# A change to a kernel

A Trainium2 kernel in raw Bass. Each change is traced through the code before it is run; then its result is given, and at the end why.

## The inputs

From the reference program:

~~~python
D_MODEL = 1024
BATCH = 1
SEQ = 256
DEPTH = 1
GRID_W = 64
CTX_LEN = 256
CHUNK = 64
GLA_HEADS = 4
GLA_DK = 64
GLA_DV = 128
GLA_GATE_RANK = 16
GLA_GATE_TAU = 16.0
RET_HEADS = 4
RET_DK = 128
RET_DV = 128
RET_GAMMA_EXP0 = 5
ROPE_BASE = 10000.0
N_EXPERTS = 16
EC_CAPACITY_FACTOR = 2
EXPERT_FF = 1408
N_ADA = 6
EPS = 1e-6
GLA_QK = GLA_HEADS * GLA_DK
GLA_V = GLA_HEADS * GLA_DV
RET_QK = RET_HEADS * RET_DK
RET_V = RET_HEADS * RET_DV
MIX_WIDTH = GLA_V + RET_V
IN_WIDTHS = (GLA_QK, GLA_QK, GLA_V, 2 * GLA_GATE_RANK, GLA_V, RET_QK, RET_QK, RET_V, RET_V)
IN_WIDTH = sum(IN_WIDTHS)
IN_SPLIT_POINTS = tuple(int(p) for p in np.cumsum(IN_WIDTHS)[:-1])
F32 = jnp.float32
DEPTH_2 = 2
D_MIX = D_MODEL
N_MIXERS = 4
GROUP_W = D_MIX // N_MIXERS
N_PARTS = 10
D_IN = N_PARTS * GROUP_W
CONV_A_K = 31
DIFF_HEADS = 4
DIFF_DQK = GROUP_W // (2 * DIFF_HEADS)
DIFF_DV = 2 * DIFF_DQK
ROPE_HALF = DIFF_DQK // 2
Q_BLOCK = 128
CHUNK_2 = 128
SG_GROUPS = 4
CONV_D_K = 3
def setup_inputs(seed=0):
    out = dict(first_inputs(seed))
    for name, value in second_inputs(seed + 1).items():
        if name != "x":
            out[name + "_2"] = value
    return out
def setup_inputs(seed=0):
    import zlib
    import numpy as np
    out = dict(_drawn_inputs(seed))
    spreads = {}
    factors = {'norm1_w': 4.676,
     'gla_gate_b': 5.121,
     'gla_norm_w': 8.0,
     'ret_norm_w': 7.799,
     'norm2_w': 5.976,
     'conv_a_b_2': 8.0,
     'ln_a_g_2': 7.263,
     'ln_a_b_2': 64.0,
     'lam_q1_2': 4.025,
     'lam_k1_2': 5.82,
     'lam_q2_2': 8.0,
     'lam_k2_2': 8.0,
     'subln_g_2': 7.027,
     'sg_ln_g_2': 7.622,
     'sg_ln_b_2': 64.0,
     'sg_b_2': 7.55,
     'norm2_g_2': 3.54}
    for name, (base, spread) in spreads.items():
        noise = np.random.default_rng([zlib.crc32(name.encode()), seed]).standard_normal(out[name].shape)
        drawn = base * np.exp(spread * noise) if base else spread * noise
        out[name] = jnp.asarray(drawn.astype(out[name].dtype))
    for name, factor in factors.items():
        out[name] = (out[name] * factor).astype(out[name].dtype)
    return out
~~~

## The kernel

This version passes the check below. Parts that the changes do not touch are left out, as marked.

~~~python
from contextlib import ExitStack
import numpy as np
import concourse.bass as bass
from concourse import mybir
F32 = mybir.dt.float32
F32R = mybir.dt.float32r
ACT = mybir.ActivationFunctionType
ALU = mybir.AluOpType
AX = mybir.AxisListType
P = 128
T = 256
N2 = 2 * T
D = 1024
KT = D // P
# ... lines 15 to 20 left out
E, CAP, FF = 16, 32, 1408
FT = FF // P
FQ = FF // 4
GW = 256
# ... lines 25 to 55 left out
    same = (j // CH) == (i // CH)
# ... lines 57 to 97 left out
def build(nc, ap, out):
    with ExitStack() as ctx:
        TOTAL = 53003
        big = ctx.enter_context(nc.sbuf_tensor("big", [P, TOTAL], F32))
# ... lines 102 to 104 left out
        def S(name):
            if name not in sems:
                sems[name] = ctx.enter_context(nc.semaphore(name))
            return sems[name]
# ... lines 109 to 115 left out
        def view(off, *dims, parts=slice(0, P)):
            n = 1
            for d in dims:
                n *= d
            a = big[parts, off:off + n]
            if len(dims) == 2:
                a = a.rearrange("p (a b) -> p a b", a=dims[0])
            if len(dims) == 3:
                a = a.rearrange("p (a b c) -> p a b c", a=dims[0], b=dims[1])
            if len(dims) == 4:
                a = a.rearrange("p (a b c d) -> p a b c d", a=dims[0], b=dims[1], c=dims[2])
            return a
# ... lines 128 to 195 left out
        RING = 4
        B3, b3_end = offsets([
            ("xeT", KT * E * CAP), ("gs", FQ), ("gu", FQ), ("hx", FT * CAP), ("ye", 256), ("bcs", 512), ("selg", T),
            ("pa", 512), ("ring", RING * 1024)], 6 * MSLOT)
# ... lines 200 to 203 left out
        def b3(name, *dims, parts=slice(0, P)):
            return view((B3 if name in B3 else B3R)[name][0], *dims, parts=parts)
# ... lines 206 to 217 left out
        B4, b4_end = offsets([
            ("qf", 512), ("uf", 512), ("sv", 512), ("bg", 512), ("tg", 512), ("tc", 512), ("glu", 2 * GLU_W),
            ("cx", 2 * CX_W), ("E", 2048), ("WT", 1024), ("s4", 64), ("ada2", 2 * KT * 256)], ARENA2)
# ... lines 221 to 232 left out
        ada2 = [view(B4["ada2"][0] + n * KT * 256, KT, 256) for n in range(2)]
# ... lines 234 to 251 left out
        def ring_unit(v, k):
            return view(B3["ring"][0] + v % RING * 1024, k, 1024 // k)
        C_SQ1, C_PROJ, C_ATT, C_LN, C_OUT, C_SQ2, C_MLP = 0, 5, 25, 45, 50, 66, 72
        C_STEPS = C_MLP + 128
        C_ORDER = [0, 1, 2, 3, 8, 9, 10, 11, 12, 13, 4, 5, 6, 7, 14, 15, 16, 17, 18, 19]
        C_TILES = [("A", "gate", 0), ("A", "gate", 1), ("D", "val", 0), ("D", "val", 1), ("A", "q", 0), ("A", "q", 1),
# ... lines 258 to 264 left out
        def c_proj_at(step):
            return (step - C_PROJ) // 2, (step - C_PROJ) % 2
# ... lines 267 to 269 left out
        C_MLP_ORDER = [("up", 0)] + [x for r in range(7) for x in (("up", r + 1), ("down", r))] + [("down", 7)]
        def c_mlp_at(step):
            n = step - C_MLP
            kind, r = C_MLP_ORDER[n // 8]
            return kind, r, n % 8 // 2, n % 2
        def c_tile_end(n):
            return max(v for v in range(20) if C_UNIT_TILE[v] == n)
        def c_tile_ready(n):
            return S("c_used"), c_tile_end(n) + 1
        C_TILE_AT = {C_PROJ + 2 * c_tile_end(n) + 1: n for n in range(len(C_TILES))}
        def c_mlp_ready(kind, r, u):
            return S("c_used"), 28 + 4 * C_MLP_ORDER.index((kind, r)) + u + 1
        def c_steps_at(t):
            a, b = (C_STEPS * min(x, 188) // 188 for x in (t, t + 1))
            return range(a, b)
# ... lines 285 to 380 left out
            def emptied(self, n):
                o = self.owner[n]
                return S("tile_out_" + o), sum(1 for x in self.owner[:n + 1] if x == o)
        NORMS = [(0, 0, N2), (1, 1, T), (None, 2, T), (2, 3, T), (3, 5, T), (4, 4, N2), (5, 6, T), (None, 7, T)]
        SPLIT_NORM = {0: 0, 3: 1, 4: 2, 5: 3, 6: 4}
        H_SPLIT_AT = {0: 0, 3: KT, 4: 3 * KT, 5: 4 * KT, 6: 6 * KT}
        def proj2_tiles(layer):
            nf, nk = T, (T, N2)[layer]
            def fm(col, m, owner, dst, func, n=nf):
                return (P, n, False, col + m * P, None, owner, dst, func)
            out = [[fm(256, m, "A", tg[:, m, 0:nf], "sigmoid") for m in range(2)]
                   + [fm(0, m, "D", glu[:, m, 0:nf // T, 15:15 + T], ("times", tg[:, m, 0:nf], m)) for m in range(2)],
                   [fm(0, m, "A", tc[:, m, 0:nf], None) for m in range(2)]
                   + [fm(256, m, "D", cx[:, m, 0:nf // T, 1:1 + T], ("times", tc[:, m, 0:nf], m)) for m in range(2)],
                   [fm(0, m, "A", qf[:, m, 0:nf], None) for m in range(2)]
                   + [fm(256, m, "A", kf[:, m, 0:nk], None, nk) for m in range(2)],
                   [(P, nk, True, 0, None, "A", vt[:, m * nk // T:(m + 1) * nk // T, :], None) for m in range(2)]
                   + [fm(256, m, "A", uf[:, m, 0:nf], "gelu") for m in range(2)],
                   [(P, nf, True, 0, None, "A", sv[:, m * nf // T:(m + 1) * nf // T, :], "gelu") for m in range(2)]
                   + [fm(256, m, "A", bgf[:, m, 0:nf], None) for m in range(2)]]
            return out
        sq_out, ROLLED = view(B4["E"][0], KT, T), {4: "out", 5: "h", 6: "out", 7: "h"}
        PROJ2_AT, OUT2_AT, at = [], [], PROJ1_END[-1] + KT
        for l_ in range(2):
            PROJ2_AT.append(at)
            at += sum(len(g) for g in proj2_tiles(l_))
            OUT2_AT.append(at)
            at += KT
        def attn_units(layer):
            return [(0, qt, hh) for qt in range(2) for hh in range(4)]
        UNIT_AT = [8, 16]
        ADA_AT_UNIT = [[0, 1], [2], [3, 4], [5], [6, 7], [8], [9, 10], [11]]
        def n_a(groups):
            return sum(t[5] == "A" for g in groups for t in g)
        def n_d(groups):
            return sum(t[5] == "D" for g in groups for t in g)
        D_TILES_AFTER_OUT = [n_d(proj1_tiles()) + 1 + KT + sum(n_d(proj2_tiles(x)) + KT for x in range(l_ + 1))
                             for l_ in range(2)]
        A_TILES_BEFORE = [n_a(proj1_tiles()), n_a(proj1_tiles()) + n_a(proj2_tiles(0))]
        ADA_FIRST = 4
        ADA_LATER = [(0, j) for j in range(ADA_FIRST, 12)] + [(1, j) for j in range(12)]
        ADA_ROUNDS = [ADA_LATER[a:a + 3] for a in range(0, len(ADA_LATER), 3)]
        ADA_BEFORE = [2, 1, 1]
        def ring_free(ring, r):
            return 1 + ADA_BEFORE[ring] + r
        def credit(eng, names):
            for name in names:
                eng.sem_inc(S(name), 1)
        block = ctx.enter_context(nc.Block())
        @block.sync
        def _(sp):
            used = [0] * NSLOT
            freed = [(S(f"slot_free{c}"), 5) if c < 3 else None for c in range(NSLOT)]
            def load(s, dst, src, freed_by):
                if freed[s] is not None:
                    sp.wait_ge(*freed[s])
                sp.dma_start(dst, src).then_inc(S(f"slot_full{s}"), 16)
                used[s] += 1
                freed[s] = freed_by
            sp.dma_start(big[:, PERS + names2["c0"][0]:PERS + names2["c0"][0] + C0_N], ap["c0"]).then_inc(S("first_in"), 16)
            sp.dma_start(big[:, PERS + names2["v0"][0]:PERS + names2["v0"][0] + V0_N], ap["v0"]).then_inc(S("first_in"), 16)
            sp.dma_start(resid[:, :, 0:T], ap["xT"]).then_inc(S("tokens_in"), 16)
            sp.dma_start(resid[:, :, T:N2], ap["ctxT"]).then_inc(S("tokens_in"), 16)
            for c in range(3):
                freed[c] = None
            for j in range(ADA_FIRST):
                c = j % 3
                load(c, slot(c, KT, 512), ap["w_ada"][j], (S(f"slot_free{c}"), j // 3 + 2))
            for n in range(len(PROJ1)):
                load(n % 2, slot(n % 2, KT, 512), ap["w_in"][n],
                     (S("w_lo_ready"), 4 * (n + 1) + LEAD))
            freed[2] = (S("tile_in"), PROJ1_END[-1])
            for r, chunks in enumerate(ADA_ROUNDS):
                for q, (l_, j) in enumerate(chunks):
                    c = (1 + q) % 3
                    load(c, slot(c, KT, 512), ap["w_ada"][j] if l_ == 0 else ap["ada_w_2"][l_ - 1, j],
                         (S(f"slot_free{c}"), ring_free(c, r) + 1))
            for n in range(2):
                load((n + 1) % 3, slot((n + 1) % 3, KT, 512), ap["w_out"][n],
                     (S("tile_in"), PROJ1_END[-1] + 4 * (n + 1)))
# ... lines 461 to 466 stand in the diff
                    sp.wait_ge(S("moe_used"), n - 5)
                if q < 8:
                    dst, src = moe_slot(n % 6, 2, FF), wg[i, q] if q < 4 else wu[i, q - 4]
                else:
# ... lines 471 to 476 stand in the diff
                for q in range(7):
                    load(q % 3, slot(q % 3, KT, 512),
                         ap["w_in_2"][layer, q] if q < 5 else ap["w_out_2"][layer, q - 5],
                         (S("w_lo_ready"), split_no(layer, 4 * (q + 1)) + LEAD))
                mlp_loads.append(used[:4])
                for s in range(3):
                    sp.wait_ge(*freed[s])
                sp.wait_ge(S("mix2_ready"), layer + 1)
                b = split_no(layer, 28)
                w1, w2 = ap["mlp_w1_2"][layer], ap["mlp_w2_2"][layer]
                with sp.Fori(0, 4) as i:
                    for c in range(2):
                        sp.wait_ge(S("w_lo_ready"), b + 16 * i + 4 * c + 4)
                        sp.dma_start(slot(c, KT, 512), w1[i * 2 + c]).then_inc(S(f"slot_full{c}"), 16)
                    for c in range(2):
                        sp.wait_ge(S("w_lo_ready"), b + 16 * i + 4 * c + 12)
                        sp.dma_start(slot(MLP_SLOT[2 + c], 4, D), w2[i * 2 + c]).then_inc(S(f"slot_full{2 + c}"), 16)
                for c in range(2):
                    used[c] += 4
                    used[2 + c] += 4
                for s in range(3):
                    freed[s] = (S("w_lo_ready"), b + 64 + 4 * s + 4)
            sp.wait_ge(S("final"), 1)
            sp.dma_start(out, resid[:, :, 0:T]).then_inc(S("stored"), 16)
            sp.wait_ge(S("stored"), 16)
        @block.gpsimd
        def _(pool):
            pool.wait_ge(S("slot_free0"), 3)
            pool.dma_start(wgz, ap["wgz"]).then_inc(S("gate_in"), 16)
            pool.dma_start(gw[0:33, :], ap["gw"]).then_inc(S("gate_in"), 16)
            pool.dma_start(big[:, PERS + names2["cR"][0]:PERS + names2["cR"][0] + C1_N], ap["c1"]).then_inc(S("c1_in"), 16)
            pool.dma_start(wr, ap["wr"]).then_inc(S("c1_in"), 16)
            pool.wait_ge(S("la_lg_wk"), 1)
            pool.dma_start(resid[:, :, T:N2], ap["ctx2T"]).then_inc(S("second_in"), 16)
            pool.wait_ge(S("mix1_ready"), 1)
            at = PERS + names2["cR"][0]
            pool.dma_start(big[:, at:at + C2_N], ap["c2"]).then_inc(S("second_in"), 16)
# ... lines 514 to 536 stand in the diff
            tiles = Tiles()
            credit(pe, [f"slot_free{s}" for s in range(3)] + [f"ada_cols{c}" for c in range(3)] + ["h1_ps0", "h1_ps1"])
            for c in range(2):
                pe.sem_inc(S(f"y_ps{c}"), 9)
            def mm(o, l, r, start=True, stop=True):
                return nc.tensor.matmul(o, l, r, start=start, stop=stop)
            def take(s):
                pe.wait_ge(S(f"slot_full{s}"), 16 * (used[s] + 1))
            def ada_chunk(c, ring, before, b, block, banks):
                pe.wait_ge(S(f"slot_full{ring}"), b)
                pe.wait_ge(S(f"ada_part{c}"), before + 1)
                for kk in range(2):
                    for g in range(4):
                        k = 2 * g + kk
                        m = mm(PB[banks[c]][32 * g:32 * g + 32, :], csil[:, block, k, :],
                               slot(ring, KT, 512)[:, k, :], kk == 0, kk == 1)
                m.then_inc(S(f"slot_free{ring}"), 1)
            def ada_columns(c, before, first_row, banks):
                pe.wait_ge(S(f"ada_part{c}"), before + 2)
                for q in range(4):
                    m = mm(PB[banks[3]][:, bass.ds(first_row + 2 * q, 2)], part[:, c, q * P:(q + 1) * P], sel2)
                m.then_inc(S(f"ada_cols{c}"), 1)
            def ada_first(j):
                c = j % 3
                ada_chunk(c, c, j // 3, 16 * (used[c] + 1), 0, (0, 1, 2, 7))
                used[c] += 1
                ada_columns(c, j // 3, 8 * j, (0, 1, 2, 7))
            def ada_round(r):
                banks = (0, 1, 2, 3)
                chunks = ADA_ROUNDS[r]
                for c, (l_, j) in enumerate(chunks):
                    ring = (1 + c) % 3
                    ada_chunk(c, ring, ADA_BEFORE[c] + r, 16 * (used[ring] + 1), min(l_, 1), banks)
                    used[ring] += 1
                    if c:
                        ada_columns(c - 1, ADA_BEFORE[c - 1] + r, 96 * chunks[c - 1][0] + 8 * chunks[c - 1][1], banks)
                c = len(chunks) - 1
                ada_columns(c, ADA_BEFORE[c] + r, 96 * chunks[c][0] + 8 * chunks[c][1], banks)
            def norm(k, n):
                pe.wait_ge(S("sq_sum"), k + 1)
                sq = sq_out if ROLLED.get(k) == "out" else h
                for tt in range(n // P):
                    m = mm(PB[4][:, 2 * tt:2 * tt + 2], sq[:, 0, tt * P:(tt + 1) * P], ones[:, 0:2])
                m.then_inc(S("ss"), 1)
                pe.wait_ge(S("diag"), k + 1)
                mm(PB[4][:, 0:n], ones, rs[:, 0:n]).then_inc(S("rstd_ps"), 1)
            def bank_free(n):
                if n >= 4:
                    s, v = tiles.emptied(n - 4)
                    pe.wait_ge(s, v)
            def project(spec, weights, src):
                M, N, _, col, _, owner, _, _ = spec
                n = tiles.add(owner)
                bank_free(n)
                for k in range(KT):
                    m = mm(PB[n % 4][0:M, 0:N], weights[:, k, col:col + P], src[:, k, 0:N], k == 0, k == KT - 1)
                m.then_inc(S("tile_in"), 1)
                return m
            def split_product(o, st, mv, first, last):
                mm(o, st[0], mv[0], first, False)
                mm(o, st[1], mv[0], False, False)
                return mm(o, st[0], mv[1], False, last)
            pe.wait_ge(S("first_in"), 32)
            pe.wait_ge(S("silu_c"), 2)
            for j in range(ADA_FIRST - 1):
                ada_first(j)
            norm(0, N2)
            ada_first(ADA_FIRST - 1)
            for c in range(2):
                used[c] += (4, 3)[c]
            pe.wait_ge(S("gate_in"), 32)
            for p, pair in enumerate(proj1_pairs()):
                pe.wait_ge(S("w_lo_ready"), 2 * p + 2 + LEAD)
                for x, (_, N, tt, col, owner, _, _) in enumerate(pair):
                    t = tiles.add(owner)
                    bank_free(t)
                    for y in range(1 if tt is None else 2):
                        for k in range(KT):
                            if p == 0 and x == 0:
                                pe.wait_ge(S("h_split"), k + 1)
# ... lines 617 to 738 left out
            for n, src in enumerate((rq, rk)):
                for half in range(2):
# ... lines 741 to 743 left out
                    m = mm(PB[b], c1("rot1", P), src[:, 2 * half:2 * half + 2, :])
# ... lines 745 to 823 left out
            for k in range(KT):
                if k >= 4:
                    pe.wait_ge(S("xeT_out"), k - 3)
# ... lines 827 to 829 left out
            pe.wait_ge(S("xeT_out"), KT)
# ... lines 831 to 870 left out
            def ring_take(v):
                pe.wait_ge(S(f"ring_full{v % RING}"), 16 * (v // RING + 1))
# ... lines 873 to 876 left out
            def c_project(v, half):
                t = C_UNIT_TILE[v]
                j = C_ORDER[v]
# ... lines 880 to 884 left out
                if j not in PAIRS:
# ... lines 886 to 889 left out
                    if half:
                        m.then_inc(S("c_used"), 1)
# ... lines 892 to 899 left out
                if x:
                    m.then_inc(S("c_used"), 1)
# ... lines 902 to 924 left out
            def ctx_step(step):
                if step in (C_SQ1 + 1, C_SQ2 + 1):
                    pe.wait_ge(S("c_sq"), 2 * (1 + (step > C_PROJ)))
                    c_norm_sum()
                if C_PROJ <= step < C_PROJ + 40:
                    if step == C_PROJ:
# ... lines 931 to 944 left out
                if C_ATT <= step < C_PROJ + 40:
# ... lines 946 to 969 left out
                if C_OUT <= step < C_OUT + 16:
                    dt, half = (step - C_OUT) // 2, (step - C_OUT) % 2
                    if step == C_OUT:
# ... lines 973 to 980 left out
                    if half:
                        m.then_inc(S("c_used"), 1)
                if step >= C_MLP:
                    kind, r, u, half = c_mlp_at(step)
                    v = 28 + (step - C_MLP) // 2
                    if step == C_MLP:
# ... lines 987 to 989 left out
                    if kind == "up":
# ... lines 991 to 1002 left out
                            m = mm(PB[2 + n % 2][:, half * T:(half + 1) * T], ring_unit(v, 4)[:, q, half * P:(half + 1) * P],
                                   c_h1[:, r % 2, q, :], q == 0, q == 3)
                    if half:
                        m.then_inc(S("c_used"), 1)
            for i in range(E):
                for q in range(12):
                    expert_step(i, q)
                    for step in c_steps_at(12 * i + q):
                        ctx_step(step)
            pe.wait_ge(S("ye_out"), E)
            pe.wait_ge(S("selg_ready"), E)
            scatter(E - 1, 0)
            pe.wait_ge(S("acc_done"), 2 * E - 1)
            scatter(E - 1, 1)
            pe.wait_ge(S("acc_done"), 2 * E)
            norm(2, T)
            for layer in range(2):
                nf = T
                k0 = 3 + 2 * layer
                norm(k0, NORMS[k0][2])
                def layer_norm_sums(r):
                    pe.wait_ge(S("ln_in"), 2 * layer + r + 3)
                    for m_ in range(2):
                        src = acca if r == 0 else ln_sq
                        m = mm(PB[6][:, 0:nf], ones, src[:, m_, 0:nf], m_ == 0, m_ == 1)
                    m.then_inc(S("ln_ps"), 1)
                def w_parts(n, k, kts=KT, m=0):
                    return tuple(w_split(t, n, kts)[:, k, m * P:(m + 1) * P] for t in (w_hi, w_lo))
                def unit_product(j, n, tok_major, owner, h_before):
                    t = tiles.add(owner)
                    bank_free(t)
                    pe.wait_ge(S("w_lo_ready"), split_no(layer, unit_tiles(j)) + LEAD)
                    o = PB[t % 4]
                    if tok_major:
                        for x in range(n // GW):
                            a = (j % 2 * n // GW + x) * P
                            for k in range(KT):
                                w = tuple(w_split(v, j - j % 2 + k // 4, 4)[:, k % 4, :] for v in (w_hi, w_lo))
                                m = split_product(o[:, x * GW:(x + 1) * GW],
                                                  (h_hi[k][:, a:a + P], h_lo[k][:, a:a + P]), w, k == 0, k == KT - 1)
                    else:
                        for k in range(KT):
                            if h_before is not None:
                                pe.wait_ge(S("h_split"), h_before + k + 1)
                            m = split_product(o[:, 0:n], w_parts(j, k), (h_hi[k][:, 0:n], h_lo[k][:, 0:n]),
                                              k == 0, k == KT - 1)
                    m.then_inc(S("tile_in"), 1)
                for g, group in enumerate(proj2_tiles(layer)):
                    if g == 4:
                        pe.wait_ge(S("tile_out_A"), A_TILES_BEFORE[layer] + n_a(proj2_tiles(layer)[:3]))
                        mm(PB[4], c2("rot2", P), qf[:, :, 0:T]).then_inc(S("rope2_ps"), 1)
                        mm(PB[5], c2("rot2", P), kf[:, :, 0:T]).then_inc(S("rope2_ps"), 1)
                        layer_norm_sums(0)
                    for x, (_, n, tok_major, _, _, owner, _, _) in enumerate(group):
                        if g == 4 and x == 2:
                            layer_norm_sums(1)
                        unit_product(4 * g + x, n, tok_major, owner, KT + 24 * layer if 4 * g + x == 0 else None)
                for x in ("A", "D"):
                    pe.wait_ge(S("tile_out_" + x), tiles.owner.count(x))
                pe.wait_ge(S("qk2_ready"), layer + 1)
                units = attn_units(layer)
                u0 = UNIT_AT[layer]
                def scores(u):
                    s_, qt, hh = units[u]
                    if u >= 2:
                        pe.wait_ge(S("exp_done"), u0 + u - 1)
                    a, nk = (hh % 2) * 64, 512 if s_ == 0 else 256
                    for comp in range(2):
                        r = slice(a + 32 * comp, a + 32 * comp + 32)
                        m = mm(PB[2 * (u % 2) + comp][:, 0:nk], qf[r, hh // 2, s_ * T + qt * P:s_ * T + (qt + 1) * P],
                               kf[r, hh // 2, N2 - nk:N2])
                    m.then_inc(S("asc_ps"), 1)
                def weigh_values(u):
                    s_, qt, hh = units[u]
                    nkt = 4 if s_ == 0 else 2
                    pe.wait_ge(S("wt_ready"), u0 + u + 1)
                    for kt in range(nkt):
                        m = mm(PB[6 + s_][(hh % 2) * 64:(hh % 2) * 64 + 64,
                                          (hh // 2) * T + qt * P:(hh // 2) * T + (qt + 1) * P],
                               vt[:, 4 - nkt + kt, hh * 64:(hh + 1) * 64], WT[:, u % 2, kt * P:(kt + 1) * P],
# ... lines 1083 to 1089 stand in the diff
                        for g in range(4):
                            m = mm(PB[7][32 * g:32 * g + 32, 0:256], csil[:, 1, 2 * g + kk, :], ada2[n % 2][:, 2 * g + kk, :],
                                   kk == 0, kk == 1)
                    m.then_inc(S("ada2_used"), 1)
                def ada_cols(n):
                    pe.wait_ge(S("ada2_part"), n + 1)
                    for q in range(2):
                        m = mm(PB[5][:, 4 * n + 2 * q:4 * n + 2 * q + 2], part2[:, q * P:(q + 1) * P], sel2)
                    m.then_inc(S("ada2_cols"), 1)
                scores(0)
                scores(1)
                for u, (s_, qt, hh) in enumerate(units):
                    if u + 2 < len(units):
                        scores(u + 2)
                    if layer == 0:
                        if u:
                            ada_cols(2 * u - 1)
                        ada_rows(2 * u)
                    pe.wait_ge(S("w_ready"), u0 + u + 1)
                    if u:
                        pe.wait_ge(S("wt_ready"), u0 + u)
                    for kt in range(4):
                        m = nc.tensor.transpose(PB[4][:, kt * P:(kt + 1) * P],
                                                Eb[:, u % 2, 0, kt * P:(kt + 1) * P], ident)
                    m.then_inc(S("wt_ps"), 1)
                    if u:
                        weigh_values(u - 1)
                    if layer == 0:
                        ada_cols(2 * u)
                        ada_rows(2 * u + 1)
                    if u == len(units) - 1:
                        pe.wait_ge(S("exp_done"), u0 + len(units))
                        pe.wait_ge(S("svn_ready"), layer + 2)
                        for g in range(4):
                            for x in range(nf // P):
                                m = mm(PB[g // 2][(g % 2) * 64:(g % 2) * 64 + 64, x * P:(x + 1) * P],
                                       sv[:, x, g * 64:(g + 1) * 64], sgw[:, layer, g, :])
                        m.then_inc(S("sg_ps"), 1)
                weigh_values(len(units) - 1)
                if layer == 0:
                    ada_cols(15)
                    ada_rows(16)
                pe.wait_ge(S("osq_ready"), layer + 2)
                for m_ in range(2):
                    for x in range(nf // P):
                        c_ = 2 * (m_ * (nf // P) + x)
                        m = mm(PB[2][:, c_:c_ + 2], tg[:, m_, x * P:(x + 1) * P], c2("ones64", P)[:, 0:P:64])
                m.then_inc(S("oss_ps"), 1)
                pe.wait_ge(S("o_wide"), layer + 1)
                for m_ in range(2):
                    for x in range(nf // P):
                        c_ = (m_ * (nf // P) + x) * P
                        m = mm(PB[2 + m_][:, x * P:(x + 1) * P], view(B4["tc"][0], 4 * P)[:, c_:c_ + P], ident)
                m.then_inc(S("o_rstd_ps"), 1)
                if layer == 0:
                    ada_cols(16)
                    ada_rows(17)
                pe.wait_ge(S("h_split"), KT + 24 * layer + 16)
                for q in range(KT):
                    unit_product(20 + q, nf, False, "D", None)
                pe.wait_ge(S("tile_out_D"), tiles.owner.count("D"))
                if layer == 0:
                    for n in range(18, 24):
                        ada_cols(n - 1)
                        ada_rows(n)
                    ada_cols(23)
                norm(k0 + 1, nf)
                if layer == 0:
                    pe.wait_ge(S("mod_out"), 4)
                b = split_no(layer, 28) + LEAD
                with pe.Fori(0, 4) as i:
                    for c in range(2):
                        for q in range(4):
                            n = 4 * c + q
                            pe.wait_ge(S("w_lo_ready"), b + 16 * i + n + 1)
                            pe.wait_ge(S("h1_relu"), 32 * layer + 8 * i + n + 1)
                            for k in range(KT):
                                if n == 0:
                                    pe.wait_ge(S("h_split"), KT + 24 * layer + 16 + k + 1)
                                m = split_product(PB[q][:, 0:nf], w_parts(n, k), (h_hi[k][:, 0:nf], h_lo[k][:, 0:nf]),
# ... lines 1170 to 1184 left out
        NORM_SETS = [(0, 0, 8), (0, 1, 32), (1, 3, 8), (1, 5, 32), (2, 4, 8), (2, 6, 32)]
        U_AT = {(0, 0): (5, 0), (2, 0): (5, 256), (2, 1): (6, 0), (1, 0): (7, 0), (1, 1): (7, 256), (3, 1): (4, 0)}
        @block.scalar
        def _(act):
# ... lines 1189 to 1197 left out
            def ada_round(r):
                for c in range(len(ADA_ROUNDS[r])):
                    ring = (1 + c) % 3
                    act.wait_ge(S(f"slot_free{ring}"), ring_free(ring, r) + 1)
# ... lines 1202 to 1208 left out
            def norm_affine(k):
                act.wait_ge(S("hn"), 1)
                a = NORMS[k][0]
                layer, _, row = NORM_SETS[a]
# ... lines 1213 to 1222 left out
            def norm_high(k):
                a, _, n = NORMS[k]
                layer, _, row = NORM_SETS[a]
# ... lines 1226 to 1247 left out
            for p, pair in enumerate(proj1_pairs()):
# ... lines 1249 to 1254 left out
                for M, N, tt, _, owner, dst, func in pair:
                    if owner == "A":
                        act.wait_ge(S("tile_in"), n + 1)
                        src = PB[n % 4][0:M, 0:N]
                        if tt is not None:
                            src = src.rearrange("p (t n) -> p t n", n=256)
                        if func == "silu":
                            i_ = A(dst, src, ACT.Silu)
                        else:
                            i_ = A(dst, src, ACT.Copy, scale=func or 1.0)
# ... lines 1265 to 1342 left out
            for k in range(KT):
                act.wait_ge(S("xeT_ps"), k + 1)
                A(xeT[:, k, :], PB[k % 4], ACT.Copy).then_inc(S("xeT_out"), 1)
# ... lines 1346 to 1363 left out
            def c_evict(n):
                _, kind, m_ = C_TILES[n]
                act.wait_ge(*c_tile_ready(n))
                bank, func = PB[C_BANK[n]], C_FUNC.get(kind, ACT.Copy)
                if kind in ("v", "sv"):
                    dst = vt[:, 2:4, :] if kind == "v" else c_sv
                    i_ = A(dst, bank[:, :].rearrange("p (a b) -> p a b", a=2), func)
                else:
                    i_ = A(C_INTO[kind][:, m_, :], bank[:, 0:T], func)
# ... lines 1373 to 1385 left out
            def ctx_step(step):
# ... lines 1387 to 1401 left out
                if step == C_PROJ + 2:
# ... lines 1403 to 1425 left out
                if step >= C_MLP and (step - C_MLP) % 2:
                    kind, r, u_, _ = c_mlp_at(step)
                    n = 4 * r + u_
                    if kind == "up":
                        act.wait_ge(*c_mlp_ready(kind, r, u_))
# ... lines 1431 to 1433 left out
            for i in range(E):
                for q in range(12):
                    expert_step(i, q)
                    for step in c_steps_at(12 * i + q):
# ... lines 1438 to 1443 left out
            for layer in range(2):
# ... lines 1445 to 1470 left out
                for group in proj2_tiles(layer):
                    for M, N, tok_major, _, _, owner, dst, func in group:
                        if owner == "A":
                            act.wait_ge(S("tile_in"), n + 1)
                            src = PB[n % 4][0:M, 0:N]
                            if tok_major:
                                src = src.rearrange("p (t n) -> p t n", n=GW)
                            A(dst, src, FUNC[func]).then_inc(S("tile_out_A"), 1)
# ... lines 1479 to 1571 left out
        def _(dve):
# ... lines 1573 to 1597 left out
            def norm_apply(k, n):
                dve.wait_ge(S("rstd_ps"), k + 1)
                rstd = PB[4]
                a, w, _ = NORMS[k]
# ... lines 1602 to 1606 left out
                layer, _, row = NORM_SETS[a]
# ... lines 1608 to 1665 left out
            for p, pair in enumerate(proj1_pairs()):
                for M, N, tt_, _, owner, dst, func in pair:
# ... lines 1668 to 1714 left out
            for step in range(1, 4):
                for d, (c_old, c_new) in enumerate(((step - 1, step), (4 - step, 3 - step))):
                    bank, col = U_AT[(c_old, d)]
                    for hp in range(2):
# ... lines 1719 to 1724 left out
                        elif d == 1 and hp == 1:
# ... lines 1726 to 1749 left out
            for n, src in enumerate((rq, rk)):
                for half in range(2):
# ... lines 1752 to 1755 left out
                    sh = src[:, 2 * half:2 * half + 2, :]
# ... lines 1757 to 1865 left out
            def c_taps(src, acc, w, x, bias):
                for m_ in range(2):
                    win, sc = src[:, m_, x:x + T], w[:, m_, x:x + 1]
# ... lines 1869 to 1871 left out
                    elif bias is not None:
# ... lines 1873 to 1909 left out
            def c_tile(n):
                _, kind, m_ = C_TILES[n]
                dve.wait_ge(*c_tile_ready(n))
                dve.wait_ge(*c_evicted((0 if kind == "val" else 9) + m_))
                dst, src = (c_glu[:, m_, 15:15 + T], c_tg) if kind == "val" else (c_cx[:, m_, 1:1 + T], c_tc)
                tt(dst, PB[C_BANK[n]][:, 0:T], src[:, m_, :], ALU.mult).then_inc(S("c_out_D"), 1)
            def c_mixer_step(step):
                ln_sq_c = view(BC["glu"][0], 2, T)
                if step == C_PROJ:
# ... lines 1919 to 1926 left out
                if step == C_PROJ + 3:
# ... lines 1928 to 1982 left out
            def c_residual(dt, src, row):
                return V.scalar_tensor_tensor(c_x[:, dt, :], src, modv[:, 1, row + dt, 1:2], c_x[:, dt, :],
                                              ALU.mult, ALU.add)
            def ctx_step(step):
# ... lines 1987 to 2001 left out
                if C_PROJ + 8 <= step < C_PROJ + 39:
                    x = step - C_PROJ - 8
# ... lines 2004 to 2006 left out
                if step in (C_PROJ + 30, C_PROJ + 32, C_PROJ + 34):
                    x = (step - C_PROJ - 30) // 2
# ... lines 2009 to 2012 left out
                if C_OUT <= step < C_OUT + 16 and (step - C_OUT) % 2:
                    dt = (step - C_OUT) // 2
                    dve.wait_ge(S("c_used"), 21 + dt)
                    c_residual(dt, PB[dt % 4][:, 0:T], 16).then_inc(S("c_res"), 1)
                if step >= C_MLP and (step - C_MLP) % 2:
                    kind, r, u_, _ = c_mlp_at(step)
                    n = 4 * r + u_
                    if kind == "up":
# ... lines 2021 to 2023 left out
                    else:
                        dve.wait_ge(*c_mlp_ready(kind, r, u_))
# ... lines 2026 to 2029 left out
            for i in range(E):
                for q in range(12):
                    expert_step(i, q)
                    for step in c_steps_at(12 * i + q):
# ... lines 2034 to 2040 left out
            for layer in range(2):
# ... lines 2042 to 2069 left out
                def taps(src, acc, w, first, last, bias):
                    for x in range(first, last):
                        for m in range(2):
                            win = src[:, m, 0:ns, x:x + T]
# ... lines 2074 to 2084 left out
                for g, group in enumerate(proj2_tiles(layer)[:2]):
                    for x, (M, N, _, _, _, owner, dst, func) in enumerate(group):
# ... lines 2087 to 2111 left out
                for x, src in enumerate((qf, kf)):
# ... lines 2113 to 2115 left out
                    link(tt(src[:, :, 0:T], src[:, :, 0:T], bc(c2("cos2", T), 1, [P, 2, T]), ALU.mult))
                    i_ = tt(src[:, :, 0:T], src[:, :, 0:T], t2, ALU.add)
# ... lines 2118 to 2262 left out
def pack_inputs(inputs):
    I = {k: np.asarray(v) for k, v in inputs.items()}
# ... lines 2265 to 2279 left out
    per = []
# ... lines 2281 to 2317 left out
    arr["u_in_2"] = np.concatenate(
        [w0[512 * (j % 2):512 * (j % 2 + 1), PARTS2[j // 4] * GW:][:, :GW].reshape(4, P, GW).transpose(1, 0, 2).reshape(1, P, -1)
         if j in (12, 13, 16, 17) else columns(w0, [PARTS2[j // 4] * GW + fm_at[j // 4][j % 4]], P) for j in range(20)])
    arr["u_out_2"] = columns(I["w_out_2"][0], range(0, D, P), P)
    arr["u_w1_2"] = columns(I["mlp_w1_2"][0], range(0, D_FF, P), P)
    arr["u_w2_2"] = np.ascontiguousarray(
        I["mlp_w2_2"][0].reshape(8, 4, P, 4, 256).transpose(0, 3, 2, 1, 4)).reshape(32, P, 1024)
    arr["ada_half"] = blocks(I["ada_w_2"][1], range(0, 6 * D, 256), 256)
    arr["mlp_w2_2"] = np.ascontiguousarray(I["mlp_w2_2"].reshape(2, 8, 4, P, D).transpose(0, 1, 3, 2, 4))
    return arr
def kernel(**inputs):
# ... lines 2329 to 2332 left out
    aps = {k: nc.dram_tensor(f"in_{k}", a.shape, mybir.dt.from_np(a.dtype), kind="ExternalInput").ap()
           for k, a in arrays.items()}
    out = nc.dram_tensor("out", (P, KT, T), F32, kind="ExternalOutput").ap()
# ... lines 2336 to 2339 left out
~~~

## The check

Each version is built for the chip and then run in the instruction-level simulator with its race detector on. The run must end, and the outputs must be finite and agree with the reference within bounds. A version can fail by a data race, a semaphore race, a deadlock, NaN or inf, wrong values, a read of memory that it has not written, or a refusal by the build. The simulator fills memory that was never written with NaN and refuses most reads of bytes that still belong to an earlier tile.

## Change 1, to the kernel above

~~~diff
--- before.py
+++ after.py
@@ -461,6 +461,23 @@
             sp.wait_ge(S("tile_in"), PROJ1_END[-1] + KT)
             wg, wu = ap["w_exp_gate"], ap["w_exp_up"]
             wd = ap["w_exp_down"][0].rearrange("e (p t) n -> e p t n", t=FT)
+            def unit_load(v):
+                if v >= RING:
+                    sp.wait_ge(S("c_used"), v - RING + 1)
+                if v < 20:
+                    src = ap["u_in_2"][C_ORDER[v]]
+                elif v < 28:
+                    src = ap["u_out_2"][v - 20]
+                else:
+                    kind, r, u, _ = c_mlp_at(C_MLP + 2 * (v - 28))
+                    src = ap["u_w1_2" if kind == "up" else "u_w2_2"][4 * r + u]
+                sp.dma_start(view(B3["ring"][0] + v % RING * 1024, 1024), src).then_inc(S(f"ring_full{v % RING}"), 16)
+            def last_step(v):
+                if v < 20:
+                    return C_PROJ + 2 * v + 1
+                return C_OUT + 2 * (v - 20) + 1 if v < 28 else C_MLP + 2 * (v - 28) + 1
+            free_at = [next(t for t in range(189) if last_step(v - RING) in c_steps_at(t)) if v >= RING else -6
+                       for v in range(92)]
             for n in range(12 * E):
                 i, q = n // 12, n % 12
                 if n >= 6:
@@ -471,6 +488,11 @@
                     a, b = DOWN_T[q - 8]
                     dst, src = moe_slot(n % 6, b - a, D), wd[i][:, a:b, :]
                 sp.dma_start(dst, src).then_inc(S(f"moe_full{n % 6}"), 16)
+                if n == 5:
+                    sp.wait_ge(S("xeT_out"), KT)
+                for v in range(92):
+                    if free_at[v] == n - 6 or n == 5 and free_at[v] == -6:
+                        unit_load(v)
             for s in range(3):
                 freed[s] = (S("moe_used"), 12 * E - 4 + s)
             for layer in range(2):
@@ -514,23 +536,11 @@
             pool.dma_start(big[:, at + C2_N:at + C2_N + 1024], ap["sgw"]).then_inc(S("second_in"), 16)
             at = PERS + V2_BASE
             pool.dma_start(big[:, at:at + 2 * V2_N], ap["v2"]).then_inc(S("second_in"), 16)
-            pool.wait_ge(S("xeT_out"), KT)
-            for v in range(28 + 64):
-                if v >= RING:
-                    pool.wait_ge(S("c_used"), v - RING + 1)
-                if v < 20:
-                    src = ap["u_in_2"][C_ORDER[v]]
-                elif v < 28:
-                    src = ap["u_out_2"][v - 20]
-                else:
-                    kind, r, u, _ = c_mlp_at(C_MLP + 2 * (v - 28))
-                    src = ap["u_w1_2" if kind == "up" else "u_w2_2"][4 * r + u]
-                pool.dma_start(view(B3["ring"][0] + v % RING * 1024, 1024), src).then_inc(S(f"ring_full{v % RING}"), 16)
             pool.wait_ge(S("x_in2"), 1)
             for n in range(24):
                 if n >= 2:
                     pool.wait_ge(S("ada2_used"), n - 1)
-                pool.dma_start(ada2[n % 2], ap["ada_half"][n]).then_inc(S(f"ring_full{n % 2}"), 16)
+                pool.dma_start(ada2[n % 2], ap["ada_half"][n]).then_inc(S(f"ada2_full{n % 2}"), 16)
         @block.tensor
         def _(pe):
             used = [0] * NSLOT
@@ -1083,7 +1093,7 @@
                                kt == 0, kt == nkt - 1)
                     m.then_inc(S("pv_ps"), 1)
                 def ada_rows(n):
-                    pe.wait_ge(S(f"ring_full{n % 2}"), 16 * (23 + n // 2 + 1))
+                    pe.wait_ge(S(f"ada2_full{n % 2}"), 16 * (n // 2 + 1))
                     if n:
                         pe.wait_ge(S("ada2_part"), n)
                     for kk in range(2):
~~~

### Trace

1. The hunks, in order.
- Hunk 1 (sync queue): defines `unit_load(v)`, `last_step(v)` and the list `free_at`. These touch the four ring slots at `B3["ring"]` (1024 floats per partition each), `ring_full0..3` and `c_used`.
- Hunk 2 (sync queue): in the loop over `n` in `range(12 * E)`, adds a wait on `xeT_out` at `n == 5` and an inner loop that calls `unit_load(v)`.
- Hunk 3 (gpsimd queue): removes the wait on `xeT_out`, the 92 unit loads and their `c_used` waits. The `ada2` loads now increment `ada2_full0/1`, not `ring_full0/1`.
- Hunk 4 (tensor): `ada_rows` waits on `ada2_full{n % 2}` with `16 * (n // 2 + 1)`.

2. `last_step`. For v<20 it gives 5+2v+1, the second half of a projection unit, which agrees with `c_proj_at`. For v=20 it gives 50+1=51, and for v=28 it gives 72+1=73. In `ctx_step`, `if half: m.then_inc(S("c_used"), 1)` increments at those odd halves for the output and MLP steps. `c_tile_ready` counts `c_tile_end(n) + 1`, so one increment per unit holds for projections as well. The constants agree.

3. Does `next(...)` in `free_at` always find a t, and is every unit issued within n ≤ 191? `c_steps_at(t)` is range(200·t//188, 200·(t+1)//188), so it covers steps 0 to 199 over t=0..187.
- v=4: `last_step(0)` = 6. t=5 gives range(5,6) and t=6 gives range(6,7), so free_at is 6 and the load is at n=12.
- v=48: `last_step(44)` = 72+32+1 = 105. t=98 gives 104, t=99 gives 105 and t=100 gives 106, so free_at is 99 and n=105.
- v=91: `last_step(87)` = 72+118+1 = 191. t=180 gives 191 and t=181 gives 192, so free_at is 180 and n=186.
All are below 192, so units 4 to 91 are issued once each and in time.

4. Can the interleaving deadlock? At n=12 the sync queue waits `moe_used` ≥ 7, then, after the expert load, `c_used` ≥ 1 for v=4. The tensor engine does `expert_step(i, q)` and then `ctx_step` at t=6, which needs expert loads up to number 6 and unit 0. Both were issued earlier on the sync queue. At n=186 the wait is `c_used` ≥ 88, met by tensor work at t=180, whose expert loads are out. Unit v+4 is next needed about eight steps after unit v is freed, and it is issued once t0 is finished, so no cycle shows. At n=5 the wait `xeT_out` ≥ 8 is met by scalar copies of the gather, which come before `expert_step`; the printed lines there wait on `xeT_ps`, not on unit loads. This closes on the printed lines.

5. The first four units. The list stores `-6` for v=0..3. The selecting line is `if free_at[v] == n - 6 or n == 5 and free_at[v] == -6`. `and` binds before `or`. By hand:
- n=0: n−6 = −6, so the first operand is true for v=0,1,2,3. All four units are issued.
- n=1..4: n−6 is −5..−2, which matches nothing.
- n=5: the first operand is false at −1, but `n == 5 and free_at[v] == -6` is true, so units 0..3 are issued again.
- n=6..11: n−6 is 0..5 and the smallest real free_at is 6, so nothing is issued.
The first four units are therefore loaded twice.

6. Is the early issue at n=0 guarded? For v<RING, `unit_load` takes no wait, since `if v >= RING` is false. The only printed guard before it is `sp.wait_ge(S("tile_in"), PROJ1_END[-1] + KT)`. The removed gpsimd code had `pool.wait_ge(S("xeT_out"), KT)` ahead of these writes, and the new one comes only at n=5. Whether an earlier tenant of the ring bytes is still live at n=0 depends on arena lines left out, so that conflict remains possible and is not counted as shown.

7. Are the two writes of each slot ordered? The n=0 load of unit 0 writes `view(B3["ring"][0] + 0, 1024)` and posts 16 on `ring_full0`. The n=5 load writes the same bytes and posts 16 on `ring_full0` again. Between them the sync queue waits only on `xeT_out`; the expert loads n=1..5 have no `moe_used` wait. No printed line of the sync queue waits on `ring_full`, and `xeT_out` comes from scalar copies after `xeT_ps`. The Trainium skill states that two DMAs on the same engine or queue are not ordered and that only the completion semaphore of the first orders them. So the pairs of writes are unordered on every schedule, for all four slots. The source is the same, but the accesses still conflict.

8. What does the tensor engine see? `ring_take(0)` waits `ring_full0` ≥ 16·(0//4+1) = 16. The n=0 load alone can meet this, so the tensor engine can read slot 0 while the n=5 load is still writing it: a second unordered pair. The two increments of 16 both go to `ring_full0`. For v=6 the wait is 32, which the duplicate already fills, so unit 6 can be read before its own load lands and unit 2's weights can be multiplied in its place. Wrong values would follow for later units if the run went on.

9. The `ada2` side. The gpsimd loads alternate `ada2_full0/1`, and load n≥2 waits `ada2_used` ≥ n−1. `ada_rows(0)` waits 16, `ada_rows(1)` waits 16 on the other semaphore, `ada_rows(12)` waits 112 on `ada2_full0`, and `ada_rows(23)` waits 16·12 = 192 on `ada2_full1`, which 12 loads reach. The old constant 23 was 92/4 ring uses per slot and is rightly gone. `ada2_full` is a fresh name made by `S`. The first loads follow `x_in2` ≥ 1; its increment is in lines left out. The counts close.

10. Weighing. The certain fault is the double issue from `-6 == 0 - 6`. Its first certain consequence is the pair of unordered DMA writes to the same ring slots, at n=5 (an earlier conflict with an old tenant at n=0 would be of the same kind). The doubled `ring_full` count is met only when the tensor engine reaches `ring_take(0)`, after the second issue, and wrong values come later still. The forecast is a data race, with a semaphore race as the nearest alternative.

Verdict before the run: it fails with a data race (chance of passing: 4 in 100).

### Result

The version failed with a data race.

~~~text
RaceCondition: Single-core race (core 0)
WRITE(big) without proper synchronization with prior op WRITE(big) that updates ring_full0 to 16, but this WRITE only waited on ring_full0 >= 0. Both are SDMA packets (numbered per (queue, engine) ring, over the whole run, in the order their producers registered them): prior is packets on HWDGE queue of SP (qSPDynamicHW) engines 0,1,2,3,4,5,6,7,8,9,10,11,12,13,14,15 (#38 on engine 0); current is packets on HWDGE queue of SP (qSPDynamicHW) engines 0,1,2,3,4,5,6,7,8,9,10,11,12,13,14,15 (#47 on engine 0): same ring (engine 0), but no packet from #38 up to (not including) #47 carries DMB or WB, an [cut]
Prior Instruction I-165 :  SP DMACopy out=[dt.float32@big_set+25120:[[53003, 128], [1, 1024]]] in=[dt.float32@in_u_in_2_set:[[1024, 128], [1, 1024]]] queue=qSPDynamicHW mode=Copy oob_is_err=True cce_op=AluOpType.bypass single_packet=False ant_dge_precooked=True  update:S[ring_full0]+=16
Current Instruction I-175 :  SP DMACopy wait:S[xeT_out]>=8 out=[dt.float32@big_set+25120:[[53003, 128], [1, 1024]]] in=[dt.float32@in_u_in_2_set:[[1024, 128], [1, 1024]]] queue=qSPDynamicHW mode=Copy oob_is_err=True cce_op=AluOpType.bypass single_packet=False ant_dge_precooked=True  update:S[ring_full0]+=16
~~~

## Trying a fix

Steps 5 and 7 found it: I-165 is unit 0's load at n=0 and I-175, with wait xeT_out>=8, its load at n=5. Both write big+25120 on qSPDynamicHW; only `ring_full0` to 16 would order them. The sentinel must match n=5 alone, behind that wait, so -1 replaces -6.

~~~diff
--- before.py
+++ after.py
@@ -477,5 +477,5 @@
                     return C_PROJ + 2 * v + 1
                 return C_OUT + 2 * (v - 20) + 1 if v < 28 else C_MLP + 2 * (v - 28) + 1
-            free_at = [next(t for t in range(189) if last_step(v - RING) in c_steps_at(t)) if v >= RING else -6
+            free_at = [next(t for t in range(189) if last_step(v - RING) in c_steps_at(t)) if v >= RING else -1
                        for v in range(92)]
             for n in range(12 * E):
@@ -492,5 +492,5 @@
                     sp.wait_ge(S("xeT_out"), KT)
                 for v in range(92):
-                    if free_at[v] == n - 6 or n == 5 and free_at[v] == -6:
+                    if free_at[v] == n - 6:
                         unit_load(v)
             for s in range(3):
~~~

With -1, units 0 to 3 match n - 6 only at n=5, after `xeT_out`, and every unit is loaded once, 23 per slot, as `ring_take` counts. Units 4 to 91 keep their places, the first at n=12. The remaining risk is a hidden second fault: a deadlock at the new `c_used` waits, or the `ada2` loads, whose order after the ring now rests on the left-out increment of `x_in2`. Both look sound, so a pass is likely. Chance of passing: 87 in 100.

The patched version passed the check.

The pass confirms the cause. The patch cures the fault: it adds no wait and gives up no part of the change. "only `ring_full0` to 16 would order them" is too narrow, since the message also allows a DMB or WB packet between the two. The forecast's view of `x_in2` rests on a left-out line. The run shows no fault there, but it tested the hunks only together, and the patched version was not run on a chip.

## Why change 1 failed

The rule comes from the message and from the DMA page of the Trainium skill: a DMA is not ordered after an earlier one's write by sharing its queue; the wait on the earlier one's completion semaphore orders them. Before the change, the gpsimd loop issued each unit once, behind `xeT_out`, with a `c_used` wait from v = 4 on.

A chip is exposed too (not run). The two writes carry the same bytes, but the duplicate's 16 already meets `ring_take(6)`, so unit 6 may be used before its own load lands.

The trace in hindsight. The forecast was right, by the right cause. Step 5 decided it, and step 7 gave the pair the message names.

Step 4 found no deadlock, and the patched version ran to its end.

Steps 4 and 6 rest partly on left-out lines. The old-tenant conflict of step 6 is not settled: the failing run reported nothing before the second write. The patched version issues the first four only after `xeT_out`, and it has no doubled `ring_full`.

To carry over. When a list of issue times uses a sentinel such as -6, put the first loop values into the comparison and check that the sentinel cannot equal a computed value where no issue is meant, so that each load is issued exactly once.
